# A change to a kernel

A Trainium2 kernel in Tile for eight cores. Each change is traced through the code before it is run; then its result is given, and at the end why.

## The inputs

From the reference program:

~~~python
D_MODEL = 2048
BATCH = 1
SEQ = 256
DEPTH = 2
HEAD_DIM = 128
N_Q_HEADS = 12
N_KV_HEADS = 4
GROUP = N_Q_HEADS // N_KV_HEADS
N_MEM_HEADS = 4
MEM_LEN = 256
WINDOW = 128
SW_BLOCK = 128
MOBA_BLOCK = 256
MOBA_TOPK = 3
MOBA_Q_CHUNK = 16
D_FF = 4 * D_MODEL
N_A_LAYERS = DEPTH // 2
N_B_LAYERS = DEPTH - N_A_LAYERS
ALPHA = (2 * DEPTH) ** 0.25
BETA = (8 * DEPTH) ** -0.25
LN_EPS = 1e-5
NEG_INF = -1e30
Q_W = N_Q_HEADS * HEAD_DIM
KV_W = N_KV_HEADS * HEAD_DIM
MQ_W = N_MEM_HEADS * HEAD_DIM
MIX_W = Q_W + MQ_W
IN_A_W = Q_W + 2 * KV_W + MQ_W
kernel_name = "yoco_swa_sink_moba_memory_deepnorm"
_drawn_inputs = setup_float32
def setup_float32(seed: int = 0) -> dict:
    key = jax.random.key(0)
    ks = jax.random.split(key, 12)
    nrm = jax.random.normal
    s = D_MODEL ** -0.5
    x = nrm(ks[0], (BATCH, SEQ, D_MODEL), jnp.float32)
    mem = nrm(ks[1], (BATCH, MEM_LEN, D_MODEL), jnp.float32)
    col_a = jnp.concatenate([jnp.ones((Q_W + KV_W,)), jnp.full((KV_W,), BETA),
                             jnp.ones((MQ_W,))]).astype(jnp.float32)
    w_in_a = nrm(ks[2], (N_A_LAYERS, D_MODEL, IN_A_W), jnp.float32) * s * col_a
    sinks_a = nrm(ks[3], (N_A_LAYERS, N_Q_HEADS), jnp.float32) * 0.5
    w_q_b = nrm(ks[4], (N_B_LAYERS, D_MODEL, MIX_W), jnp.float32) * s
    col_kv = jnp.concatenate([jnp.ones((KV_W,)), jnp.full((KV_W,), BETA)]).astype(jnp.float32)
    w_kv_shared = nrm(ks[5], (D_MODEL, 2 * KV_W), jnp.float32) * s * col_kv
    col_m = jnp.concatenate([jnp.ones((MQ_W,)), jnp.full((MQ_W,), BETA)]).astype(jnp.float32)
    w_mem_kv = nrm(ks[6], (DEPTH, D_MODEL, 2 * MQ_W), jnp.float32) * s * col_m
    w_o = nrm(ks[7], (DEPTH, MIX_W, D_MODEL), jnp.float32) * (MIX_W ** -0.5) * BETA
    w_up = nrm(ks[8], (DEPTH, D_MODEL, D_FF), jnp.float32) * s
    w_down = nrm(ks[9], (DEPTH, D_FF, D_MODEL), jnp.float32) * (D_FF ** -0.5) * BETA
    ln_g = 1.0 + 0.02 * nrm(ks[10], (DEPTH, 2, D_MODEL), jnp.float32)
    ln_b = 0.02 * nrm(ks[11], (DEPTH, 2, D_MODEL), jnp.float32)
    return {"x": x, "mem": mem, "w_in_a": w_in_a, "sinks_a": sinks_a, "w_q_b": w_q_b,
            "w_kv_shared": w_kv_shared, "w_mem_kv": w_mem_kv, "w_o": w_o,
            "w_up": w_up, "w_down": w_down, "ln_g": ln_g, "ln_b": ln_b}
def setup_float32(seed=0):
    import zlib
    import numpy as np
    out = dict(_drawn_inputs(seed))
    spreads = {}
    factors = {'mem': 4.319, 'sinks_a': 8.0, 'w_mem_kv': 3.655}
    for name, (base, spread) in spreads.items():
        noise = np.random.default_rng([zlib.crc32(name.encode()), seed]).standard_normal(out[name].shape)
        drawn = base * np.exp(spread * noise) if base else spread * noise
        out[name] = __import__('jax').numpy.asarray(drawn.astype(out[name].dtype))
    for name, factor in factors.items():
        out[name] = (out[name] * factor).astype(out[name].dtype)
    return out
def setup_inputs():
    return {k: jnp.asarray(v).astype(jnp.bfloat16) for k, v in setup_float32(0).items()}
~~~

## The kernel

This version passes the check below.

~~~python
import numpy as np
import ml_dtypes
import concourse.bass as bass
from concourse import mybir
BF = mybir.dt.bfloat16
F32 = mybir.dt.float32
ALU = mybir.AluOpType
ACTF = mybir.ActivationFunctionType
ALPHA = 4.0 ** 0.25
EPS = 1e-5
SCALE = 128.0 ** -0.5
GROUPS = [list(range(8))]
DEPTH_Q = 3
KORD = list(range(0, 16, 2)) + list(range(1, 16, 2))
def input_shard_spec():
    c = ("core_a", "core_b", "hbm")
    return {
        "mem": (None, None, c),
        "w_up": (None, None, c),
        "w_down": (None, c, None),
    }
def _tables():
    slopes = (2.0 ** (-8.0 * np.arange(1, 13) / 12.0)).astype(np.float32)
    per = np.zeros((8, 128, 6), np.float32)
    sel = np.zeros((8, 13, 2), np.float32)
    for r in range(8):
        p, par = r // 2, r % 2
        ha = 3 * p + 2 * par
        pair = [slopes[ha], np.float32(0.0) if par else slopes[3 * p + 1]]
        for i in range(2):
            hi = pair[i].astype(ml_dtypes.bfloat16).astype(np.float32)
            per[r, :, 2 * i] = -hi
            per[r, :, 2 * i + 1] = -(pair[i] - hi)
        per[r, :, 4] = 1.0 - par
        per[r, :, 5] = par
        sel[r, ha, 0] = -1.0
        sel[r, 12 if par else 3 * p + 1, 1] = -1.0
    q = np.arange(128)[:, None]
    k = np.arange(128)[None, :]
    neg = -1e33
    cur = np.where(q >= k, -(q - k), neg).astype(np.float32)
    prev_w = np.where(k > q, -(q + 128 - k), neg).astype(np.float32)
    prev_c = (-(q + 128 - k)).astype(np.float32)
    d0 = np.concatenate([cur, np.full((128, 128), neg)], 1)
    dw = np.concatenate([prev_w, cur], 1)
    dc = np.concatenate([prev_c, cur], 1)
    ident = np.eye(128)
    gsel = np.zeros((128, 128))
    gsel[np.arange(128) // 16, np.arange(128)] = 1.0
    cb = np.concatenate([ident, gsel, d0, dw, dc], 1).astype(ml_dtypes.bfloat16)
    tok = np.arange(128) % 16
    bm = (tok[:, None] == tok[None, :]).astype(np.float32) / 2048.0
    return per, sel.astype(ml_dtypes.bfloat16), cb, bm
def kernel(tc, ins, outs):
    nc = tc.nc
    V, S, T, SP, G = nc.vector, nc.scalar, nc.tensor, nc.sync, nc.gpsimd
    per_np, sel_np, cb_np, bm_np = _tables()
    per_d = nc.inline_tensor(per_np, name="tab_per")
    sel_d = nc.inline_tensor(sel_np, name="tab_sel")
    cb_d = nc.inline_tensor(cb_np, name="tab_cb")
    bm_d = nc.inline_tensor(bm_np, name="tab_bm")
    pid = SP.partition_id()
    par = pid % 2
    pr = pid // 2
    prs = {"T": None, "S": None, "V": None}
    for e, eng in (("T", T), ("S", S), ("V", V)):
        prs[e] = eng.snap(eng.partition_id() // 2).with_bounds(min_val=0, max_val=3)
    ha = SP.snap(pid + pr + par).with_bounds(min_val=0, max_val=11)
    x = ins["x"]
    with (
        tc.sbuf_pool(name="w", bufs=1) as wp,
        tc.sbuf_pool(name="act", bufs=1) as ap,
        tc.sbuf_pool(name="wk", bufs=2) as wk,
        tc.psum_pool(name="ps", bufs=1) as ps,
    ):
        paced = []
        def dma(out, in_, cost=1):
            ins_ = SP.dma_start(out=out, in_=in_)
            paced.append(ins_)
            if len(paced) > DEPTH_Q:
                tc.add_manual_dep(
                    ins_.ins,
                    paced[-1 - DEPTH_Q].ins.name,
                    mybir.DependencyInfo(mybir.DependencyClass.Sync, mybir.DependencyReason.DATA),
                    reason="bound the queue ahead of exchanges",
                )
            return ins_
        def load(shape, dt, src, name, pool=ap):
            t = pool.tile(shape, dt, name=name)
            SP.dma_start(out=t[:], in_=src)
            return t
        memn = ap.tile([128, 2, 256], BF, name="memn")
        ident_t = ap.tile([128, 128], BF, name="ident")
        ident = ident_t[:]
        xn = [wk.tile([128, 2048], BF, name="y") for b in range(2)]
        def load_x(eng, b):
            for c in range(2):
                eng.dma_start(
                    out=xn[b][:, 1024 * c : 1024 * c + 1024],
                    in_=x[0, 128 * b : 128 * b + 128, 1024 * c : 1024 * c + 1024],
                )
        S.dma_start(out=ident, in_=cb_d[:, 0:128])
        S.dma_start(out=memn[:], in_=ins["mem"][0].rearrange("(h t) c -> t h c", t=128))
        load_x(S, 0)
        S.preload_act_table_set("natural_log_exp_and_others")
        def load_cols(tile_ap, src2d, off):
            for k in range(2):
                dma(
                    tile_ap[:, 8 * k : 8 * k + 8, :],
                    src2d[1024 * k : 1024 * k + 1024, bass.ds(off, 128)].rearrange("(k j) c -> j k c", j=128),
                )
        WA = ins["w_in_a"][0]
        QB = ins["w_q_b"][0]
        KVB = ins["w_kv_shared"]
        offb_a = SP.snap(128 * (3 * pr + 1) + par * (2560 - 128 - 256 * pr)).with_bounds(min_val=128, max_val=2944)
        offb_b = SP.snap(128 * (3 * pr + 1) + par * (1536 - 128 - 256 * pr)).with_bounds(min_val=128, max_val=1920)
        kvo = SP.snap(128 * pr + 512 * par).with_bounds(min_val=0, max_val=896)
        mo = SP.snap(128 * pr + 512 - 512 * par).with_bounds(min_val=0, max_val=896)
        wq, wkv, wm, wo = [], [], [], []
        wup, wdn = [], []
        def load_qkv(l):
            q_ = [wp.tile([128, 16, 128], BF, name=f"wq{l}{i}", tag=f"wq{i}") for i in range(2)]
            kv_ = wp.tile([128, 16, 128], BF, name=f"wkv{l}", tag="wkv")
            qs, ob = (WA, offb_a) if l == 0 else (QB, offb_b)
            load_cols(kv_, WA if l == 0 else KVB, kvo + 1536 if l == 0 else kvo)
            load_cols(q_[0], qs, 128 * ha)
            load_cols(q_[1], qs, ob)
            wq.append(q_)
            wkv.append(kv_)
        def load_mem(l):
            m_ = wp.tile([128, 16, 128], BF, name=f"wm{l}", tag="wm")
            load_cols(m_, ins["w_mem_kv"][l], mo)
            wm.append(m_)
        def load_wo(l):
            o_ = [wp.tile([128, 2048], BF, name=f"wo{l}{i}", tag=f"wo{i}") for i in range(2)]
            for i, off in enumerate((128 * ha, offb_b)):
                for c in range(2):
                    cs = slice(1024 * c, 1024 * c + 1024)
                    dma(o_[i][:, cs], ins["w_o"][l][bass.ds(off, 128), cs])
            wo.append(o_)
        def load_up(l):
            u_ = []
            for c in range(4):
                halves = []
                for hf in range(2):
                    t = wp.tile([128, 8, 256], BF, name=f"wu{l}{c}{hf}", tag=f"wu{c}{hf}")
                    for k in range(2):
                        r0 = 1024 * hf + 512 * k
                        dma(
                            t[:, 4 * k : 4 * k + 4, :],
                            ins["w_up"][l, r0 : r0 + 512, 256 * c : 256 * c + 256].rearrange("(k j) c -> j k c", j=128),
                        )
                    halves.append(t)
                u_.append(halves)
            wup.append(u_)
        def load_down(l):
            d_ = []
            for n in range(4):
                halves = []
                for hf in range(2):
                    t = wp.tile([128, 4, 512], BF, name=f"wd{l}{n}{hf}", tag=f"wd{n}{hf}")
                    for k in range(2):
                        r0 = 512 * hf + 256 * k
                        dma(
                            t[:, 2 * k : 2 * k + 2, :],
                            ins["w_down"][l, r0 : r0 + 256, 512 * n : 512 * n + 512].rearrange(
                                "(k j) c -> j k c", j=128
                            ),
                        )
                    halves.append(t)
                d_.append(halves)
            wdn.append(d_)
        load_mem(0)
        load_x(SP, 1)
        load_qkv(0)
        per = load([128, 6], F32, per_d[bass.ds(pid, 1), :, :].rearrange("o p c -> (o p) c"), "per")
        sel = load([13, 2], BF, sel_d[bass.ds(pid, 1), :, :].rearrange("o p c -> (o p) c"), "sel")
        sk = ap.tile([13, 1], BF, name="sk")
        G.memset(sk[:], -1e30)
        SP.dma_start(out=sk[0:12, :], in_=ins["sinks_a"].rearrange("o h -> h o"))
        cb = load([128, 896], BF, cb_d[:, 128:1024], "cb")
        gsel = cb[:, 0:128]
        dtab = [cb[:, 128 + 256 * i : 384 + 256 * i] for i in range(3)]
        load_wo(0)
        xtok = x[0].rearrange("t (f n) -> t f n", n=256)
        hown = [
            load([128, 256], BF, xtok[bass.ds(16 * pid + 128 * b, 16), :, :].rearrange("t f n -> f t n"), f"hx{b}")
            for b in range(2)
        ]
        bm = load([128, 128], F32, bm_d[:, :], "bm")
        gb_in = ap.tile([8, 4, 2, 256], BF, name="gb_in")
        SP.dma_start(out=gb_in[:, :, 0, :], in_=ins["ln_g"].rearrange("l i (f n) -> f (l i) n", n=256))
        SP.dma_start(out=gb_in[:, :, 1, :], in_=ins["ln_b"].rearrange("l i (f n) -> f (l i) n", n=256))
        load_up(0)
        load_down(0)
        load_mem(1)
        load_qkv(1)
        load_wo(1)
        load_up(1)
        load_down(1)
        def bank(tag, n, shape, dt=F32):
            return ps.tile(shape, dt, tag=tag, name=tag, bufs=n)
        ev, od = per[:, 4:5], per[:, 5:6]
        recv = [[ap.tile([128, 8, 256], BF, name=f"recv{i}{b}")[:] for b in range(2)] for i in range(2)]
        gath1 = ap.tile([128, 2, 2048], BF, name="gath1")
        gath0 = ap.tile([128, 2, 2048], BF, name="gath0")
        gath = [[g_[:, b, :] for b in range(2)] for g_ in (gath0, gath1)]
        xt = gath1[:].rearrange("p b (k t) -> p (b k) t", t=256)
        memt = ap.tile([128, 8, 2, 256], BF, name="memt")
        memt_f = memt[:].rearrange("p r c t -> p r (c t)")
        rmv = ap.tile([128, 8, 256], BF, name="rmv")
        rkv = [ap.tile([128, 8, 128], BF, name=f"rkv{b}") for b in range(2)]
        bufs = recv[0] + recv[1] + [gath0[:], gath1[:], memt[:], rmv[:], rkv[0][:], rkv[1][:]]
        with tc.collective(replica_groups=GROUPS, shared_outs=bufs, sems=30) as cc:
            sems = list(cc.sems)
            def gather(dst, src):
                s = sems.pop(0)
                inc = cc.remote_dma_broadcast_einops(dst, src, remote_sem=s, repeat="R p e -> S p R e")
                cc.wait_inc(s, inc, acquire=[dst])
            def scatter_chunk(dst, y, n, s):
                return cc.remote_dma_broadcast_einops(
                    dst[32 * n : 32 * n + 32],
                    y[:, 512 * n : 512 * n + 512],
                    remote_sem=s,
                    rearrange="R (S t) (f n) -> S (f t) R n",
                    sizes=dict(t=16, f=2),
                )
            ev_t = {}
            clock = [0.0]
            def sig(name, delay=0.0):
                ev_t[name] = clock[0] + delay
            def run(streams):
                live = [[g, 0.0, None] for g in streams]
                while live:
                    pick_ = None
                    for st in live:
                        at = st[1]
                        if st[2] is not None:
                            if st[2] not in ev_t:
                                continue
                            at = max(at, ev_t[st[2]])
                        if pick_ is None or max(at, clock[0]) < pick_[1]:
                            pick_ = (st, max(at, clock[0]))
                    st, at = pick_
                    clock[0] = at
                    try:
                        cost, delay, wait = next(st[0])
                    except StopIteration:
                        live.remove(st)
                        continue
                    clock[0] += cost
                    st[1] = clock[0] + delay
                    st[2] = wait
            locked = [False]
            def take():
                while locked[0]:
                    yield go(0, 0.1)
                locked[0] = True
            def go(cost=0.0, delay=0.0, wait=None):
                return cost, delay, wait
            slo = ap.tile([128, 2, 2, 128], BF, name="slo")
            def slopes_in():
                for i in range(2):
                    for j in range(2):
                        V.tensor_scalar(slo[:, i, j, :], ident, per[:, 2 * i + j : 2 * i + j + 1], None, ALU.mult)
            def gains_in():
                for i in range(4):
                    pg = bank("m", 2, [128, 512])
                    T.matmul(
                        pg[:], lhsT=gsel[0:8, :], rhs=gb_in[:, i].rearrange("p a n -> p (a n)"), start=True, stop=True
                    )
                    S.copy(gb[:, i].rearrange("p a n -> p (a n)"), pg[:])
            gb = ap.tile([128, 4, 2, 256], BF, name="gb")
            mt = ap.tile([128, 2, 256], BF, name="mt")
            ktb = [ap.tile([128, 2, 128], F32, name=f"ktb{l}") for l in range(2)]
            vb = [ap.tile([128, 2, 128], BF, name=f"vb{l}") for l in range(2)]
            kta = [ap.tile([128, 2, 128], BF, name=f"kta{l}") for l in range(2)]
            va = [ap.tile([128, 2, 128], BF, name=f"va{l}") for l in range(2)]
            for l in range(2):
                G.memset(kta[l][:, 1, :], 0.0)
                G.memset(va[l][:, 1, :], 0.0)
            def x_transpose(b, q):
                pt = bank("acc", 2, [128, 4, 128], BF)
                for i in range(4):
                    kb = 4 * q + i
                    T.transpose(pt[:, i, :], xn[b][:, 128 * kb : 128 * kb + 128], ident)
                dst = xt[:, 4 * q : 4 * q + 4, 128 * b : 128 * b + 128]
                if q % 2:
                    S.copy(dst, pt[:])
                else:
                    V.tensor_copy(dst, pt[:])
            def mem_transpose():
                for c in range(2):
                    pt = bank("m", 2, [128, 2, 128], BF)
                    for h in range(2):
                        T.transpose(pt[:, h, :], memn[:, h, 128 * c : 128 * c + 128], ident)
                    S.copy(mt[:, c, :], pt[:].rearrange("p h t -> p (h t)"))
                gather(memt_f, mt[:].rearrange("p c t -> p (c t)"))
            def ht_view(ap_):
                v = ap_.rearrange("p (c r f t) -> p c f r t", c=2, f=8, r=8)
                return lambda kb: v[:, kb % 2, kb // 2]
            def pick(eng, t, i):
                return t[:, bass.ds(2 * prs[eng] + i, 1), :].rearrange("p o t -> p (o t)")
            def mem_kv(l):
                pk = bank("m", 2, [128, 512])
                for kb in KORD:
                    T.matmul(
                        pk[:, 0:256],
                        lhsT=wm[l][:, kb, :],
                        rhs=memt[:, kb // 2, kb % 2, :],
                        start=kb == KORD[0],
                        stop=kb == KORD[-1],
                    )
                    if kb in (6, 14, 7, 15):
                        yield go(0.5)
                mk = wk.tile([128, 256], BF, name="mk", bufs=1)
                S.copy(mk[:], pk[:, 0:256])
                gather(rmv[:], mk[:])
                V.tensor_scalar(ktb[l][:].rearrange("p h t -> p (h t)"), pk[:, 0:256], od, None, ALU.mult)
            def mem_v(l):
                pv = bank("m", 2, [128, 2, 128], BF)
                for h in range(2):
                    T.transpose(pv[:, h, :], pick("T", rmv, 0)[:, 128 * h : 128 * h + 128], ident)
                V.tensor_scalar(vb[l][:], pv[:], od, None, ALU.mult)
                sig(f"mem{l}", 0.5)
            def kv_proj(l, ht, n):
                pk = bank("m", 2, [128, 512])
                for kb in KORD:
                    T.matmul(pk[:, 0:n], lhsT=wkv[l][:, kb, :], rhs=ht(kb), start=kb == KORD[0], stop=kb == KORD[-1])
                kv = wk.tile([128, 256], BF, name="kv", bufs=1)
                S.copy(kv[:, 0:n], pk[:, 0:n])
                return kv
            def q_proj(l, ht, n, i):
                pq = bank("up", 2, [128, 512])
                for kb in KORD:
                    T.matmul(pq[:, 0:n], lhsT=wq[l][i][:, kb, :], rhs=ht(kb), start=kb == KORD[0], stop=kb == KORD[-1])
                q = wk.tile([128, 256], F32 if i else BF, name=f"q{i}")
                S.activation(q[:, 0:n], pq[:, 0:n], ACTF.Copy, scale=-SCALE)
                return q
            def kv_in(l, b):
                pv = bank("m", 2, [128, 128], BF)
                T.transpose(pv[:], pick("T", rkv[b], 1), ident)
                S.copy(kta[l][:, b, :], pick("S", rkv[b], 0))
                V.scalar_tensor_tensor(ktb[l][:, b, :], pick("V", rkv[b], 0), ev, ktb[l][:, b, :], ALU.mult, ALU.add)
                S.copy(va[l][:, b, :], pv[:])
                V.scalar_tensor_tensor(vb[l][:, b, :], pv[:], ev, vb[l][:, b, :], ALU.mult, ALU.add)
            def bias(l, b):
                tab = dtab[0] if b == 0 else dtab[1 + l]
                pls = []
                for i in range(2):
                    pl = bank("lg", 2, [128, 512])
                    for j in range(2):
                        T.matmul(pl[:, 0:256], lhsT=slo[:, i, j, :], rhs=tab, start=j == 0, stop=False)
                    if l == 0:
                        T.matmul(
                            pl[:, 256:257],
                            lhsT=sk[:].to_broadcast([13, 128]),
                            rhs=sel[:, i : i + 1],
                            start=False,
                            stop=False,
                        )
                    pls.append(pl)
                return pls
            def attn(l, b, qt, q0, pls):
                n = 257 if l == 0 else 256
                kt, vv = (kta[l], ktb[l]), (va[l], vb[l])
                nm = wk.tile([128, 2], F32, name="nm")
                den = wk.tile([128, 2], F32, name="den")
                pe = wk.tile([128, 2, 257], F32, name="pe")
                pn = wk.tile([128, 2, 256], BF, name="pn")
                for i in range(2):
                    T.matmul(
                        pls[i][:, 0:256],
                        lhsT=qt[i][:, q0 : q0 + 128],
                        rhs=kt[i][:].rearrange("p h t -> p (h t)"),
                        start=False,
                        stop=True,
                    )
                for i in range(2):
                    V.tensor_reduce(nm[:, i : i + 1], pls[i][:, 0:n], axis=mybir.AxisListType.X, op=ALU.min)
                    S.activation(
                        pe[:, i, 0:n],
                        pls[i][:, 0:n],
                        ACTF.Exp,
                        bias=nm[:, i : i + 1],
                        scale=-1.0,
                        accum_out=den[:, i : i + 1],
                    )
                for i in range(2):
                    V.reciprocal(den[:, i : i + 1], den[:, i : i + 1])
                    V.tensor_scalar(pn[:, i, :], pe[:, i, 0:256], den[:, i : i + 1], None, ALU.mult)
                yield go(0.9, 2.4)
                pt = bank("m", 2, [128, 4, 128], BF)
                pts = wk.tile([128, 4, 128], BF, name="pts")
                for i in range(2):
                    for h in range(2):
                        T.transpose(pt[:, 2 * i + h, :], pn[:, i, 128 * h : 128 * h + 128], ident)
                    if i:
                        V.tensor_copy(pts[:, 2:4, :], pt[:, 2:4, :])
                    else:
                        S.copy(pts[:, 0:2, :], pt[:, 0:2, :])
                yield go(0.3, 0.6)
                at = wk.tile([128, 2, 128], BF, name="at")
                po = bank("m", 2, [128, 2, 128])
                for i in range(2):
                    for h in range(2):
                        T.matmul(po[:, i, :], lhsT=vv[i][:, h, :], rhs=pts[:, 2 * i + h, :], start=h == 0, stop=h == 1)
                S.copy(at[:], po[:])
                yield go(0.3, 0.6)
                return at
            def rows_out(s, b, mm, cost):
                y = wk.tile([128, 2048], BF, name="y")
                rv = recv[s % 2][b]
                sem = sems.pop(0)
                inc = 0
                for n in range(4):
                    yp = bank("acc", 2, [128, 512])
                    mm(n, yp)
                    dst = y[:, 512 * n : 512 * n + 512]
                    if n % 2:
                        V.tensor_copy(dst, yp[:])
                    else:
                        S.copy(dst, yp[:])
                    inc += scatter_chunk(rv, y, n, sem)
                    yield go(cost)
                cc.wait_inc(sem, inc, acquire=[rv])
                sig(f"y{s}{b}")
            def out_proj(l, b, at):
                def mm(n, yp):
                    for i in range(2):
                        T.matmul(
                            yp[:],
                            lhsT=at[:, i, :],
                            rhs=wo[l][i][:, 512 * n : 512 * n + 512],
                            start=i == 0,
                            stop=i == 1,
                        )
                yield from rows_out(2 * l, b, mm, 0.52)
            def up(l, ht):
                ut = wk.tile([128, 8, 128], BF, name="ut")
                for g in range(2):
                    pu = bank("up", 2, [128, 4, 128])
                    for i in range(4):
                        m = 4 * g + i
                        for kb in KORD:
                            T.matmul(
                                pu[:, i, :],
                                lhsT=wup[l][m // 2][kb // 8][:, kb % 8, 128 * (m % 2) : 128 * (m % 2) + 128],
                                rhs=ht(kb),
                                start=kb == KORD[0],
                                stop=kb == KORD[-1],
                            )
                        if i < 3:
                            yield go(1.03)
                    r = wk.tile([128, 4, 128], F32, name="r")
                    S.activation(r[:, 0:2], pu[:, 0:2], ACTF.Relu)
                    S.activation(ut[:, 4 * g : 4 * g + 2, :], r[:, 0:2], ACTF.Square)
                    V.tensor_scalar(r[:, 2:4], pu[:, 2:4], 0.0, None, ALU.max)
                    V.tensor_tensor(ut[:, 4 * g + 2 : 4 * g + 4, :], r[:, 2:4], r[:, 2:4], ALU.mult)
                    yield go(1.03)
                return ut
            def down(l, b, ut):
                def mm(n, yp):
                    for k in range(8):
                        T.matmul(
                            yp[:],
                            lhsT=ut[:, k, :],
                            rhs=wdn[l][n][k // 4][:, k % 4, :],
                            start=k == 0,
                            stop=k == 7,
                        )
                yield from rows_out(2 * l + 1, b, mm, 2.1)
            def norm(s, b):
                rv = recv[s % 2][b]
                yield go(0, 2.0)
                t1 = wk.tile([128, 4, 256], BF, name="t1")
                V.tensor_tensor(t1[:], rv[:, 0:4, :], rv[:, 4:8, :], ALU.add)
                t2 = wk.tile([128, 2, 256], BF, name="t2")
                V.tensor_tensor(t2[:], t1[:, 0:2, :], t1[:, 2:4, :], ALU.add)
                t3 = wk.tile([128, 256], F32, name="t3")
                V.tensor_tensor(t3[:], t2[:, 0, :], t2[:, 1, :], ALU.add)
                z = wk.tile([128, 256], F32, name="z")
                st = wk.tile([128, 2], F32, name="st")
                V.scalar_tensor_tensor(z[:], hown[b][:], ALPHA, t3[:], ALU.mult, ALU.add, accum_out=st[:, 0:1])
                sq = wk.tile([128, 256], F32, name="sq")
                S.activation(sq[:], z[:], ACTF.Square, accum_out=st[:, 1:2])
                yield go(0, 2.6)
                yield from take()
                pst = bank("m", 2, [128, 512])
                T.matmul(pst[:, 0:2], lhsT=bm[:], rhs=st[:], start=True, stop=True)
                mv = wk.tile([128, 2], F32, name="mv")
                mean = wk.tile([128, 2], F32, name="mean")
                V.tensor_copy(mean[:], pst[:, 0:2])
                V.scalar_tensor_tensor(mv[:, 0:1], mean[:, 0:1], mean[:, 0:1], mean[:, 1:2], ALU.mult, ALU.subtract)
                V.tensor_scalar(mv[:, 0:1], mv[:, 0:1], 0.0, EPS, ALU.min, ALU.subtract)
                S.activation(mv[:, 1:2], mv[:, 0:1], ACTF.Ln, scale=-1.0)
                S.activation(mv[:, 1:2], mv[:, 1:2], ACTF.Exp, scale=-0.5)
                zg = wk.tile([128, 256], F32, name="zg")
                V.scalar_tensor_tensor(zg[:], z[:], mean[:, 0:1], gb[:, s, 0, :], ALU.subtract, ALU.mult)
                h = ap.tile([128, 256], BF, name=f"h{s}{b}", tag=f"h{b}")
                V.scalar_tensor_tensor(h[:], zg[:], mv[:, 1:2], gb[:, s, 1, :], ALU.mult, ALU.add)
                gt = gath[s % 2][b]
                if s == 3:
                    locked[0] = False
                    gv = gt.rearrange("p (r n) -> p r n", r=8)
                    gather(gv, h[:])
                    yield go(0, 2.0)
                    o_ = outs[0][0, 128 * b : 128 * b + 128, :].rearrange("(r t) (f n) -> f t r n", r=8, f=8)
                    for f in range(8):
                        (SP if f % 2 else S).dma_start(out=o_[f], in_=gv[16 * f : 16 * f + 16])
                    return None
                yield go(0, 2.2)
                hs = wk.tile([128, 2, 128], BF, name="hs")
                gc = gt.rearrange("p (c r n) -> p c r n", c=2, r=8)
                for c in range(2):
                    pt = bank("m", 2, [128, 128], BF)
                    T.transpose(pt[:], h[:, 128 * c : 128 * c + 128], ident)
                    if c:
                        V.tensor_copy(hs[:, c, :], pt[:])
                    else:
                        S.copy(hs[:, c, :], pt[:])
                    gather(gc[:, c], hs[:, c, :])
                locked[0] = False
                hf = ap.tile([128, 256], F32, name=f"hf{s}{b}", tag=f"hf{b}")
                V.scalar_tensor_tensor(hf[:], zg[:], mv[:, 1:2], gb[:, s, 1, :], ALU.mult, ALU.add)
                hown[b] = hf
                sig(f"h{s}{b}", 2.4)
                yield go(0.1, 2.4)
                return ht_view(gt)
            qt0, pls0 = [], []
            def start():
                yield go(0, 3.0)
                mem_transpose()
                for b in range(2):
                    for q in range(4):
                        x_transpose(b, q)
                yield go(3.0, 0)
                yield from mem_kv(0)
                xr = lambda kb: xt[:, kb, :]
                kv = kv_proj(0, xr, 256)
                for b in range(2):
                    gather(rkv[b][:], kv[:, 128 * b : 128 * b + 128])
                yield go(3.0)
                slopes_in()
                qt0.append(q_proj(0, xr, 256, 0))
                yield go(3.0)
                mem_v(0)
                qt0.append(q_proj(0, xr, 256, 1))
                pls0.append(bias(0, 0))
                for b in range(2):
                    kv_in(0, b)
                    sig(f"q{b}", 0.7)
                    yield go(0.2)
                yield go(0, 0, "y01")
                gains_in()
                yield go(1.0)
            def later_mem():
                yield go(0, 0, "y10")
                yield from mem_kv(1)
                yield go(0, 3.0)
                mem_v(1)
            def block(b):
                yield go(0, 0, f"q{b}")
                pls = pls0[0] if b == 0 else bias(0, b)
                at = yield from attn(0, b, qt0, 128 * b, pls)
                yield from out_proj(0, b, at)
                ht = yield from norm(0, b)
                ut = yield from up(0, ht)
                yield go(0, 0.9)
                yield from down(0, b, ut)
                ht = yield from norm(1, b)
                kv = kv_proj(1, ht, 128)
                gather(rkv[b][:], kv[:, 0:128])
                yield go(1.0)
                qt = []
                for i in range(2):
                    qt.append(q_proj(1, ht, 128, i))
                    yield go(1.0)
                pls = bias(1, b)
                yield go(0.5, 0.3, "mem1")
                kv_in(1, b)
                yield go(0.1, 0.7)
                at = yield from attn(1, b, qt, 0, pls)
                yield from out_proj(1, b, at)
                ht = yield from norm(2, b)
                ut = yield from up(1, ht)
                yield go(0, 0.9)
                yield from down(1, b, ut)
                yield from norm(3, b)
            E = mybir.EngineType
            with tc.manual_schedule(engines={E.PE, E.Pool}):
                run([start(), block(0), block(1), later_mem()])
~~~

## The check

Each version is built for the chip and then run in the instruction-level simulator with its race detector on. The run must end, and the outputs must be finite and agree with the reference within bounds. A version can fail by a data race, a semaphore race, a deadlock, NaN or inf, wrong values, a read of memory that it has not written, or a refusal by the build. The simulator fills memory that was never written with NaN and refuses most reads of bytes that still belong to an earlier tile. Tile gives a tile its slot at its first write; tiles of one tag take their slots in the order in which the code first writes them, while other ready work may be reordered; a deadlock over slots is found when the kernel is built.

## Change 1, to the kernel above

~~~diff
--- before.py
+++ after.py
@@ -230,34 +230,34 @@
             def sig(name, delay=0.0):
                 ev_t[name] = clock[0] + delay
             def run(streams):
-                live = [[g, 0.0, None] for g in streams]
+                live = [[g, 0.0, None, 0] for g in streams]
                 while live:
-                    pick_ = None
-                    for st in live:
+                    best = None
+                    for n, st in enumerate(live):
                         at = st[1]
                         if st[2] is not None:
                             if st[2] not in ev_t:
                                 continue
                             at = max(at, ev_t[st[2]])
-                        if pick_ is None or max(at, clock[0]) < pick_[1]:
-                            pick_ = (st, max(at, clock[0]))
-                    st, at = pick_
+                        key = (max(at, clock[0]), st[3], n)
+                        if best is None or key < best[0]:
+                            best = (key, st)
+                    (at, _, _), st = best
                     clock[0] = at
                     try:
-                        cost, delay, wait = next(st[0])
+                        cost, delay, wait, low = next(st[0])
                     except StopIteration:
                         live.remove(st)
                         continue
                     clock[0] += cost
-                    st[1] = clock[0] + delay
-                    st[2] = wait
-            locked = [False]
+                    st[1:] = [clock[0] + delay, wait, low]
+            locked, locked_a = [False], [False]
             def take():
                 while locked[0]:
                     yield go(0, 0.1)
                 locked[0] = True
-            def go(cost=0.0, delay=0.0, wait=None):
-                return cost, delay, wait
+            def go(cost=0.0, delay=0.0, wait=None, low=0):
+                return cost, delay, wait, low
             slo = ap.tile([128, 2, 2, 128], BF, name="slo")
             def slopes_in():
                 for i in range(2):
@@ -363,6 +363,11 @@
                 return pls
             def attn(l, b, qt, q0, pls):
                 n = 257 if l == 0 else 256
+                while locked_a[0]:
+                    yield go(0, 0.1)
+                locked_a[0] = True
+                if pls is None:
+                    pls = bias(l, b)
                 kt, vv = (kta[l], ktb[l]), (va[l], vb[l])
                 nm = wk.tile([128, 2], F32, name="nm")
                 den = wk.tile([128, 2], F32, name="den")
@@ -389,7 +394,8 @@
                 for i in range(2):
                     V.reciprocal(den[:, i : i + 1], den[:, i : i + 1])
                     V.tensor_scalar(pn[:, i, :], pe[:, i, 0:256], den[:, i : i + 1], None, ALU.mult)
-                yield go(0.9, 2.4)
+                yield go(1.1 if l == 0 else 0.7, 2.9)
+                locked_a[0] = False
                 pt = bank("m", 2, [128, 4, 128], BF)
                 pts = wk.tile([128, 4, 128], BF, name="pts")
                 for i in range(2):
@@ -399,16 +405,16 @@
                         V.tensor_copy(pts[:, 2:4, :], pt[:, 2:4, :])
                     else:
                         S.copy(pts[:, 0:2, :], pt[:, 0:2, :])
-                yield go(0.3, 0.6)
+                yield go(0.4, 0.7)
                 at = wk.tile([128, 2, 128], BF, name="at")
                 po = bank("m", 2, [128, 2, 128])
                 for i in range(2):
                     for h in range(2):
                         T.matmul(po[:, i, :], lhsT=vv[i][:, h, :], rhs=pts[:, 2 * i + h, :], start=h == 0, stop=h == 1)
                 S.copy(at[:], po[:])
-                yield go(0.3, 0.6)
+                yield go(0.4, 0.7)
                 return at
-            def rows_out(s, b, mm, cost):
+            def rows_out(s, b, mm, cost, low):
                 y = wk.tile([128, 2048], BF, name="y")
                 rv = recv[s % 2][b]
                 sem = sems.pop(0)
@@ -417,12 +423,12 @@
                     yp = bank("acc", 2, [128, 512])
                     mm(n, yp)
                     dst = y[:, 512 * n : 512 * n + 512]
-                    if n % 2:
+                    if n % 2 and not low:
                         V.tensor_copy(dst, yp[:])
                     else:
                         S.copy(dst, yp[:])
                     inc += scatter_chunk(rv, y, n, sem)
-                    yield go(cost)
+                    yield go(cost, 0, None, low)
                 cc.wait_inc(sem, inc, acquire=[rv])
                 sig(f"y{s}{b}")
             def out_proj(l, b, at):
@@ -435,7 +441,7 @@
                             start=i == 0,
                             stop=i == 1,
                         )
-                yield from rows_out(2 * l, b, mm, 0.52)
+                yield from rows_out(2 * l, b, mm, 0.6 if l else 0.95, 0)
             def up(l, ht):
                 ut = wk.tile([128, 8, 128], BF, name="ut")
                 for g in range(2):
@@ -451,13 +457,13 @@
                                 stop=kb == KORD[-1],
                             )
                         if i < 3:
-                            yield go(1.03)
+                            yield go(1.05, 0, None, 1)
                     r = wk.tile([128, 4, 128], F32, name="r")
-                    S.activation(r[:, 0:2], pu[:, 0:2], ACTF.Relu)
-                    S.activation(ut[:, 4 * g : 4 * g + 2, :], r[:, 0:2], ACTF.Square)
-                    V.tensor_scalar(r[:, 2:4], pu[:, 2:4], 0.0, None, ALU.max)
-                    V.tensor_tensor(ut[:, 4 * g + 2 : 4 * g + 4, :], r[:, 2:4], r[:, 2:4], ALU.mult)
-                    yield go(1.03)
+                    for c in range(2):
+                        S.activation(r[:, 2 * c : 2 * c + 2], pu[:, 2 * c : 2 * c + 2], ACTF.Relu)
+                    for c in range(2):
+                        S.activation(ut[:, 4 * g + 2 * c : 4 * g + 2 * c + 2, :], r[:, 2 * c : 2 * c + 2], ACTF.Square)
+                    yield go(1.05, 0, None, 1)
                 return ut
             def down(l, b, ut):
                 def mm(n, yp):
@@ -469,10 +475,11 @@
                             start=k == 0,
                             stop=k == 7,
                         )
-                yield from rows_out(2 * l + 1, b, mm, 2.1)
+                yield from rows_out(2 * l + 1, b, mm, 2.1, 1)
             def norm(s, b):
                 rv = recv[s % 2][b]
-                yield go(0, 2.0)
+                yield go(0, 2.3)
+                yield from take()
                 t1 = wk.tile([128, 4, 256], BF, name="t1")
                 V.tensor_tensor(t1[:], rv[:, 0:4, :], rv[:, 4:8, :], ALU.add)
                 t2 = wk.tile([128, 2, 256], BF, name="t2")
@@ -483,9 +490,8 @@
                 st = wk.tile([128, 2], F32, name="st")
                 V.scalar_tensor_tensor(z[:], hown[b][:], ALPHA, t3[:], ALU.mult, ALU.add, accum_out=st[:, 0:1])
                 sq = wk.tile([128, 256], F32, name="sq")
-                S.activation(sq[:], z[:], ACTF.Square, accum_out=st[:, 1:2])
-                yield go(0, 2.6)
-                yield from take()
+                V.scalar_tensor_tensor(sq[:], z[:], 1.0, z[:], ALU.mult, ALU.mult, accum_out=st[:, 1:2])
+                yield go(0, 2.7)
                 pst = bank("m", 2, [128, 512])
                 T.matmul(pst[:, 0:2], lhsT=bm[:], rhs=st[:], start=True, stop=True)
                 mv = wk.tile([128, 2], F32, name="mv")
@@ -509,23 +515,20 @@
                     for f in range(8):
                         (SP if f % 2 else S).dma_start(out=o_[f], in_=gv[16 * f : 16 * f + 16])
                     return None
-                yield go(0, 2.2)
+                yield go(0, 2.3)
                 hs = wk.tile([128, 2, 128], BF, name="hs")
                 gc = gt.rearrange("p (c r n) -> p c r n", c=2, r=8)
                 for c in range(2):
                     pt = bank("m", 2, [128, 128], BF)
                     T.transpose(pt[:], h[:, 128 * c : 128 * c + 128], ident)
-                    if c:
-                        V.tensor_copy(hs[:, c, :], pt[:])
-                    else:
-                        S.copy(hs[:, c, :], pt[:])
+                    V.tensor_copy(hs[:, c, :], pt[:])
                     gather(gc[:, c], hs[:, c, :])
                 locked[0] = False
                 hf = ap.tile([128, 256], F32, name=f"hf{s}{b}", tag=f"hf{b}")
                 V.scalar_tensor_tensor(hf[:], zg[:], mv[:, 1:2], gb[:, s, 1, :], ALU.mult, ALU.add)
                 hown[b] = hf
-                sig(f"h{s}{b}", 2.4)
-                yield go(0.1, 2.4)
+                sig(f"h{s}{b}", 2.6)
+                yield go(0.1, 2.6)
                 return ht_view(gt)
             qt0, pls0 = [], []
             def start():
@@ -534,24 +537,26 @@
                 for b in range(2):
                     for q in range(4):
                         x_transpose(b, q)
-                yield go(3.0, 0)
+                yield go(10.0, 0)
                 yield from mem_kv(0)
+                sig("mv0", 1.5)
                 xr = lambda kb: xt[:, kb, :]
                 kv = kv_proj(0, xr, 256)
                 for b in range(2):
                     gather(rkv[b][:], kv[:, 128 * b : 128 * b + 128])
-                yield go(3.0)
+                yield go(4.0)
                 slopes_in()
                 qt0.append(q_proj(0, xr, 256, 0))
-                yield go(3.0)
+                yield go(4.0)
                 mem_v(0)
                 qt0.append(q_proj(0, xr, 256, 1))
                 pls0.append(bias(0, 0))
+                yield go(3.0)
                 for b in range(2):
                     kv_in(0, b)
-                    sig(f"q{b}", 0.7)
+                    sig(f"q{b}", 1.0)
                     yield go(0.2)
-                yield go(0, 0, "y01")
+                yield go(0, 0, "y00")
                 gains_in()
                 yield go(1.0)
             def later_mem():
@@ -561,12 +566,12 @@
                 mem_v(1)
             def block(b):
                 yield go(0, 0, f"q{b}")
-                pls = pls0[0] if b == 0 else bias(0, b)
+                pls = pls0[0] if b == 0 else None
                 at = yield from attn(0, b, qt0, 128 * b, pls)
                 yield from out_proj(0, b, at)
                 ht = yield from norm(0, b)
                 ut = yield from up(0, ht)
-                yield go(0, 0.9)
+                yield go(0, 1.0, None, 1)
                 yield from down(0, b, ut)
                 ht = yield from norm(1, b)
                 kv = kv_proj(1, ht, 128)
@@ -576,15 +581,15 @@
                 for i in range(2):
                     qt.append(q_proj(1, ht, 128, i))
                     yield go(1.0)
-                pls = bias(1, b)
-                yield go(0.5, 0.3, "mem1")
+                pls = None
+                yield go(0.0, 0.6, "mem1")
                 kv_in(1, b)
                 yield go(0.1, 0.7)
                 at = yield from attn(1, b, qt, 0, pls)
                 yield from out_proj(1, b, at)
                 ht = yield from norm(2, b)
                 ut = yield from up(1, ht)
-                yield go(0, 0.9)
+                yield go(0, 1.0, None, 1)
                 yield from down(1, b, ut)
                 yield from norm(3, b)
             E = mybir.EngineType
~~~

### Trace

1. Hunks in order.
- `run`: each stream gains a fourth field `low`. The pick key is `(max(at, clock[0]), st[3], n)`.
- `locked_a` is added, and `go` returns four values.
- `attn`: takes `locked_a`, calls `bias(l, b)` inside if `pls is None`, and releases after the first long yield. Tag `lg`.
- `rows_out`: gains a `low` argument; with `low`, all four copies out of `acc` go to S.
- `up`: Relu and Square both on S, in halves of `r` and `ut`; yields are low.
- `norm`: `take()` comes before `t1`; the square sum into `st[:, 1:2]` moves to V; both `hs` copies are now on V.
- `start`: costs change, an unused `mv0` is signalled, and `gains_in` waits for `y00` in place of `y01`.
- `block`: passes `None` for `pls`; delays change.

2. Python of `run`. Every yield goes through `go`, in `take`, `attn` and `rows_out` too, so `cost, delay, wait, low = next(st[0])` always unpacks. The key holds only numbers, so the tuple comparison never reaches the list. `st[1:] = [...]` keeps four fields. `bias` is defined before `attn`, and `pls` is rebound as a parameter.

3. Can the locks livelock the generator? `locked_a` is held across only `yield go(1.1 if l == 0 else 0.7, 2.9)`. `locked` is held across delays 2.7 and 2.3 (2.0 after its release for s == 3). None of these waits on an event, and pollers advance 0.1 each time. Both holders therefore resume and release.

4. Who takes `locked_a` first? `pls0` fills both `lg` slots from `start`. If block 1 took the lock first, its `bias(0, 1)` would sit on PE ahead of the QK matmuls that free those slots. Let kv_in(0,0) be at time 0: `q0` = 1.0 and `q1` = 1.2. Block 0 wakes at 1.0, runs to clock 2.1 and resumes at 5.0. Block 1 polls until block 0 clears `locked_a[0]` at 5.0. At 5.4 its bias takes `lg` tiles whose readers (the reduce and Exp of block 0) depend only on earlier PE work. Layer 1 repeats this with bias inside the lock. So `lg` closes.

5. Is `gb` written before norm reads it? Block 0 finishes `rows_out` at 11.4 and signals `y00`; its norm resumes no earlier than 13.7. `start` is already parked on `y00`, is index 0 with low 0, and wins the tie at 11.4. `gains_in` is emitted there, and the first read, `gb[:, s, 0, :]`, comes at about 17.45. Its four `m` tiles rotate, since no other stream holds an `m` tile at 11.4 (block 1 is past attn segment 1 and has not allocated `pt`).

6. Weight slots are the sharper question. `wup`, `wdn` and `wo` have one slot per tag, and PE runs in emitted order. If block 0 emitted `up(1)` before block 1 finished `up(0)`, PE would wait on a load that waits on later PE work. The low priority delays block 1, so the clock must be run.
- Block 1 `out_proj(0)`: 14.6 to 18.4.
- Block 0 `up(0)`: starts at 22.45, last unit ends at 32.0. Block 1 `up(0)` starts at 29.9 and gets its second unit at 32.0 to 33.05.
- Block 0 wins the low ties: `down(0)` runs 33.05 to 41.45 and `y10` is signalled.
- `later_mem` runs `mem_kv(1)` 41.45 to 43.45, ahead of low block 1.
- Block 1 unit 3 ends at 44.5, units 4 to 8 end at 49.75. `mem_v(1)` at 46.6 sets `mem1` = 47.1.
- Block 1 `down(0)` n=0: 50.75 to 52.85. Block 0 then takes kv and q projections to 55.85; block 1 n=1 ends at 57.95, n=2 at 60.15.
- Block 0 `attn(1,0)` segment 1: 60.15 to 60.85, resuming at 63.75. Block 1 n=3 ends at 62.95.
So every layer-0 use of `wo`, `wup` and `wdn` is emitted before block 0 starts `out_proj(1)`, after 63.75. SP loads in the order wo, up, down, each released by earlier PE work.

7. Tiles held across yields. `mem_kv(1)` keeps one `m` tile from 41.45 to 43.45; no other stream allocates `m` there, since block 0 sleeps until 43.75 and block 1 is low. `pu` is held by at most the two blocks, and tag `up` has two slots; the q projections of block 0 at 53.85 to 55.85 come after block 1 ended `up`. `y`, `ut`, `at`, `pts`, `pn` and `z` have two slots and at most one live tile per block. The `q0`/`q1` tags see three tiles; the layer-0 pair is freed by `attn(0,1)`, before block 1 projects again.

8. New operands. `V.scalar_tensor_tensor(sq[:], z[:], 1.0, z[:], ALU.mult, ALU.mult, accum_out=st[:, 1:2])` has two SBUF fp32 inputs starting at partition 0, so the Trainium skill's different-quadrant hang does not apply. The form with an immediate and an accumulator is used two lines above for `st[:, 0:1]`, there with `ALU.add` last. Does the accumulator sum when op1 is a multiply? The Trainium skill does not say; the printed lines give nothing that makes it a product. S reading a PSUM bank and V copying `pt` into `hs` are both legal engine accesses. Every element of `r` and `ut` is still written: halves 0:2 and 2:4, per g.

9. Remote buffers. Sends for `recv`, `gath`, `rkv` and `rmv` still follow the same data chain: for example, `mem_kv(1)` is emitted after `down(0,0)`, which needs every core's `h` for s=0, hence every core's earlier `mem_v(0)` read of `rmv`. `xt` aliases `gath1`, and s=1 gathers follow all `q_proj(0)` reads by the same chain. Semaphores: 4 at the start, 8 for rows, 12 for hs gathers, 2 final, 1 + 2 for layer 1, which is 29 of 30. Each has one user.

10. Weighing. The riskiest new access is the delayed layer-0 work of block 1 against single-slot weights; the clock run in step 6 closes it, as `down(0,1)` is emitted by 62.95. The `lg` order is closed by `locked_a`. The one line left unproved is the accumulator under a multiply. The forecast is a pass.

Verdict before the run: it passes the check (chance of passing: 86 in 100).

### Result

The version passed the check.

## Why change 1 passed

A near version read memory that it had not written, or went out of bounds:

~~~text
concourse.bass_interp.WorkerFailure: Worker process crashed during simulation: 2 (exit code 1), 4 (exit code 1), 5 (exit code 1), 7 (exit code 1), 8 (exit code 1)
Worker 2 raised RuntimeError: Attempt to read data for sbuf tensor gb_289 (id: 73) accessed memory that's uninitialized
(The other workers' errors are in this exception's `raised`, and on stderr.)
~~~

From that version to this one:

~~~diff
--- before.py
+++ after.py
@@ -557,5 +557,5 @@
                     sig(f"q{b}", 1.0)
                     yield go(0.2)
-                yield go(0, 0, "y01")
+                yield go(0, 0, "y00")
                 gains_in()
                 yield go(1.0)
~~~

Tile draws a dependency from the order in which instructions are traced, so `gains_in()` must be traced before the first `norm` reads `gb[:, s, 0, :]`. This change could most easily break that order.

`yield go(0, 0, "y00")` keeps it. Run from `kv_in(0, 0)` at clock 0, block 0 signals `y00` at 11.4. `start`, first among the streams, then writes `gb`. The read is traced at 17.45, after norm's delays of 2.3 and 2.7. Norm follows the end of the same `rows_out` that signals `y00`, so the order does not rest on block 1.

The near version, equal but for `"y01"`, waits for block 1. `locked_a` now makes the two `attn` calls take turns over their first part, up to the softmax, and `out_proj` costs 0.95 per piece. By the same clock, without `gains_in`'s 1.0, block 1's last piece ends at 17.4. Block 0 is due at 17.25, so it is picked at 17.4 too and wins by index. Its `gb` reads precede the writes, which fits the message's "sbuf tensor gb_289 ... uninitialized".

In the kernel before the change `"y01"` was safe: the attentions overlapped, `out_proj` cost 0.52, and block 1 ended near 10.9, before a read near 12.9. The rule comes from the code and the message.

On a chip. No chip run of this version is shown, and a pass in the simulator leaves that open.

The trace in hindsight. Step 5 decided it: it places `gains_in` at 11.4, on `y00`, and the first `gb` read at 17.45, and both recount. The clock run of step 6, up to 62.95 against 63.75, and the count of 29 of 30 semaphores in step 9 also recount. The run settles step 8's open doubt as far as the simulator goes: the accumulator of `V.scalar_tensor_tensor(sq[:], z[:], 1.0, z[:], ALU.mult, ALU.mult, accum_out=st[:, 1:2])` gives a sum that the check accepts. The trace had passed that point on a guess. Step 10 ranked the single-slot weights as the riskiest place; no run shown tests them on their own.

To carry over. When a change alters the costs, locks or priorities of a hand-run trace order, run the clock again for each one-time write that hangs on an event, and check that it is still traced before the first read; an event that the reader's own stream signals, with a yield before the read and a waiter that wins ties, holds that order; one from a sibling stream holds it only by timing.
